# A change to a kernel

A Trainium2 kernel in raw Bass. Each change is traced through the code before it is run; then its result is given, and at the end why.

## The inputs

From the reference program:

~~~python
D_MODEL = 1024
BATCH = 1
SEQ = 512
DEPTH = 1
CTX_LEN = 256
GRID_W = 64
GDN_HEADS = 4
GDN_HEAD_DIM = 128
GDN_WIDTH = GDN_HEADS * GDN_HEAD_DIM
CONV_W = 5
CHUNK = 64
ROPE_BASE = 10000.0
NA_HEADS = 8
NA_HEAD_DIM = 64
NA_WIDTH = NA_HEADS * NA_HEAD_DIM
NA_ROWS = 8
NA_COLS = 16
MIX_WIDTH = GDN_WIDTH + NA_WIDTH
IN_COLS = 4 * GDN_WIDTH + 4 * GDN_HEADS + 3 * NA_WIDTH
N_EXPERTS = 16
CAPACITY_FACTOR = 2
D_EXPERT = 1024
EPS = 1e-6
DEPTH_2 = 2
N_META = 16
D_MIX = D_MODEL
D_POOL = D_MIX // 4
D_CONV = D_MIX // 4
D_RET = D_MIX - D_POOL - D_CONV
POOL_WINDOWS = (2, 4, 8, 16)
N_POOL_GROUPS = len(POOL_WINDOWS)
POOL_GROUP = D_POOL // N_POOL_GROUPS
CONV_WIDTH = 31
RET_HEADS = 4
RET_HEAD_DIM = D_RET // RET_HEADS
D_FF = ((8 * D_MODEL // 3 + 63) // 64) * 64
D_IN = D_POOL + 2 * D_CONV + 4 * D_RET
DEEPNORM_ALPHA = (2.0 * DEPTH_2) ** 0.25
DEEPNORM_BETA = (8.0 * DEPTH_2) ** -0.25
LN_EPS = 1e-5
_drawn_inputs = setup_inputs
def setup_inputs(seed=0):
    out = dict(first_inputs(seed))
    for name, value in second_inputs(seed + 1).items():
        if name != "x":
            out[name + "_2"] = value
    return out
def setup_inputs(seed=0):
    import zlib
    import numpy as np
    out = dict(_drawn_inputs(seed))
    spreads = {}
    factors = {'b_mod': 3.33,
     'norm_ffn': 2.715,
     'a_log': 3.447,
     'gdn_norm': 3.768,
     'na_rpb': 8.0,
     'pool_scale_2': 5.206,
     'conv_db_2': 8.0,
     'conv_ln_g_2': 6.159,
     'conv_ln_b_2': 8.0,
     'ret_gn_g_2': 5.336}
    for name, (base, spread) in spreads.items():
        noise = np.random.default_rng([zlib.crc32(name.encode()), seed]).standard_normal(out[name].shape)
        drawn = base * np.exp(spread * noise) if base else spread * noise
        out[name] = __import__('jax').numpy.asarray(drawn.astype(out[name].dtype))
    for name, factor in factors.items():
        out[name] = (out[name] * factor).astype(out[name].dtype)
    return out
~~~

## The kernel

This version passes the check below. Parts that the changes do not touch are left out, as marked.

~~~python
import numpy as np
import concourse.bass as bass
from concourse import mybir
from contextlib import ExitStack
F32 = mybir.dt.float32
F32R = mybir.dt.float32r
U32 = mybir.dt.uint32
ALU = mybir.AluOpType
ACT = mybir.ActivationFunctionType
AX = mybir.AxisListType
P = 128
D = 1024
DK = D // P
T, TC = 512, 256
TT, TCT, NT = T // P, TC // P, (T + TC) // P
HG, DH = 4, 128
# ... lines 17 to 27 left out
SLOT = 4096
RING = 6
RING1 = 3
NE, CAP = 16, 64
NL, NMETA = 2, 16
L = T + NMETA
LH = L // 2
# ... lines 35 to 41 left out
HALF = SLOT // 2
CW = 31
RH, RD = 4, 128
# ... lines 45 to 103 left out
        for half in range(2):
# ... lines 105 to 109 left out
        for half in range(2):
# ... lines 111 to 114 left out
    out, at = {}, 0
# ... lines 116 to 121 left out
        self.arena, self.at, self.end, self.base = arena, start, end, base
    def take(self, *shape):
        n = int(np.prod(shape))
        assert self.at + n <= self.end, (self.at, n, self.end)
        v = self.arena[:, self.at - self.base:self.at - self.base + n]
        self.at += n
        if len(shape) == 2:
            v = v.rearrange("p (a b) -> p a b", a=shape[0])
        elif len(shape) == 3:
            v = v.rearrange("p (a b c) -> p a b c", a=shape[0], b=shape[1])
        return v
# ... lines 133 to 140 left out
        at = sorted(s.num for s in self.held)
# ... lines 142 to 154 left out
def build(nc, A, out):
    with ExitStack() as ctx:
        def sem(name):
            return ctx.enter_context(nc.semaphore(name))
        TOTAL = 53100
        arena_at = -(-nc.sbuf_base // 32) * 32
        arena = nc.alloc_sbuf_tensor_at("arena", [P, TOTAL], F32, offset=arena_at)
        PS = ctx.enter_context(nc.psum_tensor("PS", [P, 8, 512], F32))
# ... lines 163 to 177 left out
def first_block(E):
    nc, A, arena, PS, slots = (E[k] for k in ("nc", "A", "arena", "PS", "slots"))
    sem = PhaseSems(nc)
# ... lines 181 to 184 left out
    B.at = RING * SLOT + HT_AT
    C = {k: tab[:, a:a + n] for k, (a, n) in o1.items()}
# ... lines 187 to 192 left out
    B.at = ht_at + DK * NT * P
# ... lines 194 to 222 left out
    S = Map(arena, RING1 * SLOT, RING * SLOT)
# ... lines 224 to 229 left out
    R = Map(arena, rest_at, E["TOTAL"])
# ... lines 231 to 233 left out
    part = Map(arena, rest_at + 2 * SLOT, E["TOTAL"]).take(2, 512)
# ... lines 235 to 249 left out
    OUTROW = [None, None, GT1, SH2, A2, GT2]
    XORD = [2, 3, 4, 5, 0, 1]
# ... lines 252 to 280 left out
    def squares(act, a, b):
        for t in range(a, b):
            nc.scalar.drain()
            nc.scalar.activation(xsq, xin[:, (t - TCT) % NT, :], ACT.Square, accum_out=ss[:, t:t + 1])
        nc.scalar.drain().then_inc(sq_done, 1)
# ... lines 286 to 294 left out
        nc.vector.tensor_tensor(dg[:, a:b, :], over(C["ident"], b - a), spread(rstd[:, a:b], P), ALU.mult).then_inc(dg_sb, 1)
# ... lines 296 to 409 left out
def attention(E, V):
    nc, A, arena, PS, slots = (E[k] for k in ("nc", "A", "arena", "PS", "slots"))
    sem = V["sem"]
    used, C, yT, sm = E["used"], V["C"], V["yT"], V["sm"]
# ... lines 414 to 416 left out
    R = Map(arena, V["rest_at"], E["TOTAL"])
# ... lines 418 to 421 left out
    S = Map(arena, V["ctx_at"] + SLOT, RING * SLOT)
    BIASN, SCN = 2, 3
    W = TC + KEYS
    bias = S.take(BIASN, 2 * W)
# ... lines 426 to 439 left out
    OUTROW, part, part_late, sel, nffn, shT, a1T = (V[k] for k in ("OUTROW", "part", "part_late", "sel", "nffn", "shT", "a1T"))
    mod_ps, mod_sb, part_sb, m_used, tab_in, nffn_in = (V[k] for k in ("mod_ps", "mod_sb", "part_sb", "m_used", "tab_in", "nffn_in"))
    squares, root, diagonal, turned_half, XORD = (V[k] for k in ("squares", "root", "diagonal", "turned_half", "XORD"))
# ... lines 443 to 464 left out
        return nc.scalar.activation(o, i, ACT.Identity, bias=shT[:, k, x:x + 1], scale=a1T[:, k, x:x + 1])
# ... lines 466 to 481 left out
        u, half = TT + c, int(done is tr_a)
# ... lines 483 to 488 left out
    with nc.Block("na_project") as block:
# ... lines 490 to 506 left out
        def _(pe):
            def mod_row(g):
                first, second = mod_step(g)
# ... lines 510 to 516 left out
            def mod_piece(g):
                first, second = mod_step(g)
# ... lines 519 to 597 left out
        def _(dve):
# ... lines 599 to 611 left out
            for g in range(len(groups)):
# ... lines 613 to 621 left out
                first, second = mod_step(g)
# ... lines 623 to 675 left out
    sem = attend_sem
# ... lines 677 to 692 left out
    with nc.Block("na_attend") as block:
        @block.sync
        def _(sp):
            V["sem"].clear(sp)
# ... lines 697 to 735 left out
                            last = nc.tensor.transpose(turned(e)[:, t * P:(t + 1) * P], sc[:, j % SCN, e * W + t * P:e * W + (t + 1) * P], C["ident"])
# ... lines 737 to 756 left out
        def _(dve):
            for i in range(N + LAG + 2):
                if i < N:
# ... lines 760 to 763 left out
                    for e in range(2):
                        nc.vector.tensor_tensor_reduce(out=sc[:, i % SCN, e * W:(e + 1) * W], in0=scores(i, e), in1=bias[:, i % BIASN, e * W:(e + 1) * W],
                                                       scale=-1.0, scalar=3e38, op0=ALU.add, op1=ALU.min,
                                                       accum_out=nmx[:, 2 * (i % 4) + e:2 * (i % 4) + e + 1]).then_inc(sc_neg, 1)
# ... lines 768 to 825 left out
    V["sem"].release()
# ... lines 827 to 832 left out
def delta_rule(E, V):
    nc, A, arena, PS, slots = (E[k] for k in ("nc", "A", "arena", "PS", "slots"))
    sem = PhaseSems(nc)
    used, C, yT, sm = E["used"], V["C"], V["yT"], V["sm"]
# ... lines 837 to 840 left out
    R = Map(arena, V["rest_at"], E["TOTAL"])
    ktok, qT, kT = R.take(NT, 512), R.take(HG, T), R.take(HG, NT * P)
    sq = R.take(2, 512)
    S = Map(arena, RING1 * SLOT, RING * SLOT)
# ... lines 845 to 863 left out
        sem(x) for x in ("tk_ps", "tk_sb", "sq_sb", "ss_sb", "nrm_ready", "nrm_sqrt", "tok_ready", "pad_zero"))
# ... lines 865 to 946 left out
    (d_ps, ad_ps, kk_ps, lt_ps, a_ps, x_ps, xt_ps, ks_ps, qk_ps, qs_ps, vn_ps, o_ps, ds_ps) = ([sem(f"{x}{d}") for d in range(2)] for x in (
        "d_ps", "ad_ps", "kk_ps", "lt_ps", "a_ps", "x_ps", "xt_ps", "ks_ps", "qk_psd", "qs_ps", "vn_ps", "o_psd", "ds_ps"))
# ... lines 949 to 1031 left out
                nc.tensor.matmul(dst, C["ident"][r, r], C["ident"][r, r], start=True, stop=False)
# ... lines 1033 to 1073 left out
    def query_squares(act, t):
        for h in range(HG):
            last = nc.scalar.activation(abT[:, h * P:(h + 1) * P], qtok[:, t, h * P:(h + 1) * P], ACT.Square,
                                        accum_out=q_squares[:, 4 * t + h:4 * t + h + 1])
# ... lines 1078 to 1133 left out
                        last = nc.tensor.transpose(PS[:, 4 + u % 4, m * P:(m + 1) * P], src, C["ident"])
# ... lines 1135 to 1532 left out
                    last = nc.tensor.transpose(PS[:, FBANK[t], h * P:(h + 1) * P], o_at[t][:, h * P:(h + 1) * P], C["ident"])
# ... lines 1534 to 1648 left out
def experts(E, V):
    nc, A, arena, PS, slots = (E[k] for k in ("nc", "A", "arena", "PS", "slots"))
    sem = PhaseSems(nc)
    used, arrived, C, yT, sm = E["used"], E["arrived"], V["C"], V["yT"], V["sm"]
    GT1, A2, SH2, GT2 = V["GT1"], V["A2"], V["SH2"], V["GT2"]
    chunk_wait = V["chunk_wait"]
    R = Map(arena, V["rest_at"], E["TOTAL"])
    x1, h2 = R.take(TT, D), R.take(TT, D)
    rounded, yT_at = V["rounded"], V["rest_at"] - DK * T
    def plain(name, at, *shape):
        n = int(np.prod(shape))
        return nc.alloc_sbuf_tensor_at(name, [P, n], F32, offset=E["arena_at"] + 4 * at)[:, :].rearrange("p (a n) -> p a n", a=shape[0])
    ht_end = V["ht_at"] + DK * NT * P
    S = Map(arena, -(-(RING * SLOT + sum(offsets(table1())[0]["fold"])) // 8) * 8, ht_end)
    pieces = [S.take(DK // 2, 512) for _ in range(3)] + [yT[:, 4:DK, :]]
    y_hi, y_lo = (rounded(f"out_y_{x}", S.at + (2 * i - 6) * HALF // 2, DK, 2 * P) for i, x in enumerate(("hi", "lo")))
# ... lines 1665 to 1700 left out
        sem(x) for x in ("ht_ps", "ht_sb", "lg_ps", "lg_ready", "aff_e", "aff_done", "aft_ps", "aft_sb", "code_done",
                         "ct_ps", "code_zero"))
    def load_expert_chunk(sp, n, s):
        sp.dma_start(slots[s], A["wts"][bass.ds(W1N + RING * n + s, 1), :, :].rearrange("a p n -> (a p) n")).then_inc(arrived[s], 16)
    with nc.Block("route") as block:
# ... lines 1706 to 1764 left out
                        last = nc.tensor.transpose(PS[:, 4 * half + t, i * P:(i + 1) * P], h2[:, t, k * P:(k + 1) * P], C["ident"])
# ... lines 1766 to 1797 left out
                last = nc.tensor.transpose(PS[0:NE, 5, t * P:(t + 1) * P], aff[:, t, :], C["ident"])
            last.then_inc(aft_ps, 1)
            for _ in range(15):
                nc.tensor.matmul(PS[:, 7, :], C["ident"], h2T[:, 0, :], start=True, stop=True)
            pe.wait_ge(code_done, 1)
            for t in range(TT):
                last = nc.tensor.transpose(PS[:, 6, t * P:(t + 1) * P], code[:, t * P:(t + 1) * P], C["ident"])
            last.then_inc(ct_ps, 1)
        @block.scalar
        def _(act):
            def squares(n):
                act.wait_ge(x1_done, n + 1)
                nc.scalar.activation(sqs, x1[:, YORD[n], :], ACT.Square, accum_out=ss[:, n:n + 1])
                nc.scalar.drain().then_inc(ss_done, 1)
# ... lines 1812 to 1822 left out
            for hf in range(OUTC):
                for x in range(4):
                    nc.scalar.activation(out_part(out_hi[hf], x), out_raw(hf, x), ACT.Copy).then_inc(oh_a, 1)
                nc.scalar.activation(of_tile(y_hi, 1 - hf), of_tile(yT, 1 - hf), ACT.Copy).then_inc(yh_a, 1)
# ... lines 1827 to 1842 left out
        def _(dve):
# ... lines 1844 to 1867 left out
            def tile_low(t):
                dve.wait_ge(yh_a, 2 - t)
                nc.vector.tensor_tensor(of_tile(y_lo, t), of_tile(yT, t), of_tile(y_hi, t).bitcast(F32), ALU.subtract).then_inc(yl_v, 1)
# ... lines 1871 to 1916 left out
    xe_ps, xe_v, xe_a, gu_ps, hs_sb, hid_sb, hd_ps, hd_v, hd_a, ye_ps, ye_sb, cb_ps, cb_sb = (sem(x) for x in (
        "xe_ps", "xe_v", "xe_a", "gu_ps", "hs_sb", "hid_sb", "hd_ps", "hd_v", "hd_a", "ye_ps", "ye_sb", "cb_ps", "cb_sb"))
    gu_mid, ye_mid, oh_sb = sem("gu_mid"), sem("ye_mid"), sem("oh_sb")
    ow_sb, wt_ps, wc_sb = sem("ow_sb"), sem("wt_ps"), sem("wc_sb")
    yh_sb, yl_sb = sem("yh_sb"), sem("yl_sb")
    NP = NE // 2
    CBANK = (0, 1, 6, 7)
# ... lines 1924 to 1936 stand in the diff
    shift, total, mean, scale, low_term = (S0.take(TT) for _ in range(5))
    S0.at = -(-S0.at // 8) * 8
# ... lines 1939 to 1945 stand in the diff
        body(0)
        with eng.Fori(1, NP - 1) as i:
            body(i)
        body(NP - 1, last=True)
    with nc.Block("experts") as block:
        @block.sync
        def _(sp):
            def gate_up_used(i, s):
                sp.wait_ge(gu_ps if s % 2 else gu_mid, 4 * i + (s // 2 + 1))
            def first_round(i, s):
                if s < 2:
                    sp.wait_ge(gu_ps if s % 2 else gu_mid, 4 * i)
                else:
                    sp.wait_ge(ye_ps if s % 2 else ye_mid, 2 * i - (2 - s // 2))
                load_expert_chunk(sp, 2 * i, s)
            def second_round(i, slots_of):
# ... lines 1962 to 1967 stand in the diff
            for s in (RING - 2, RING - 1):
                gate_up_used(0, s)
                load_expert_chunk(sp, 2, s)
# ... lines 1971 to 1990 stand in the diff
            pool.wait_ge(mt_sb, 1)
            pool.wait_ge(ye_ps, 2 * NP)
            nc.gpsimd.tensor_copy(res[:, :, 0:NMETA], meta_turned)
        @block.tensor
        def _(pe):
# ... lines 1996 to 2007 left out
            def gate_up(i, j):
                for half in range(2):
                    for k in range(DK):
# ... lines 2011 to 2019 left out
                        if k % 4 == 3:
                            last.then_inc(gu_ps if k > 3 else gu_mid, 1)
# ... lines 2022 to 2034 left out
                    last = nc.tensor.transpose(PS[:, 2, t * P:(t + 1) * P], ow[:, t, :], C["ident"])
# ... lines 2036 to 2041 left out
                        last = nc.tensor.transpose(PS[:, 6 + half, f * P:(f + 1) * P], hid[:, c:c + P], C["ident"])
# ... lines 2043 to 2055 left out
            def turned_meta():
                pe.wait_ge(mt_nz, 1)
                for k in range(DK):
                    last = nc.tensor.transpose(PS[:, 3, k * NMETA:(k + 1) * NMETA], meta[:, k * P:(k + 1) * P], C["ident"][0:NMETA, 0:NMETA])
                last.then_inc(mt_ps, 1)
# ... lines 2061 to 2091 left out
                if last:
                    turned_meta()
                down(i, last)
            gather(0)
# ... lines 2096 to 2105 stand in the diff
            def second_rows(i):
# ... lines 2107 to 2112 stand in the diff
                        act.wait_ge(gu_ps, 4 * i + (2 * j + half + 1))
# ... lines 2114 to 2140 stand in the diff
                nc.scalar.activation(scale[:, 2 * n:2 * n + 2], scale[:, 2 * n:2 * n + 2], ACT.Sqrt).then_inc(sd_sb, 1)
            def first_split(x):
                act.wait_ge(arrived[0], 16 * (base[0] + NE + 1))
                at = slice(x * D, (x + 1) * D)
# ... lines 2145 to 2150 stand in the diff
            squares(1, 1)
            squares(1, 2)
            deviation(0)
            squares(1, 3)
            deviation(1)
        @block.vector
        def _(dve):
# ... lines 2158 to 2177 left out
            def combined(i, cs=range(2 * TT)):
                for c in cs:
                    t, half = divmod(c, 2)
                    dve.wait_ge(cb_ps, 8 * i + (c + 1))
# ... lines 2182 to 2187 stand in the diff
                for j in range(2):
                    (a, b) = OWN[j]
                    for half in range(2):
                        lo, hi = half * 512, (half + 1) * 512
                        dve.wait_ge(hs_sb, 4 * i + (2 * j + half + 1))
# ... lines 2193 to 2201 stand in the diff
                turned_weights(i)
                if last:
                    meta_features()
                for half in range(2):
# ... lines 2206 to 2214 stand in the diff
            def low_rows(i, half):
# ... lines 2216 to 2238 stand in the diff
                nc.vector.scalar_tensor_tensor(total, total, 1.0 / D, shift, ALU.mult, ALU.add)
                nc.vector.drain()
                nc.vector.tensor_tensor(total, total, total, ALU.mult)
            def normed(n):
                two = slice(2 * n, 2 * n + 2)
                dve.wait_ge(wq_sb, TT + 2 * n + 2)
                nc.vector.tensor_tensor(scale[:, two], w_sq[:, 0, two], w_sq[:, 1, two], ALU.add)
                nc.vector.tensor_tensor(low_term[:, two], x_sq[:, 0, two], x_sq[:, 1, two], ALU.add)
# ... lines 2247 to 2254 left out
                for t in (2 * n, 2 * n + 1):
                    nc.vector.tensor_scalar(xw[:, t, :], xw[:, t, :], mean[:, t:t + 1], scale[:, t:t + 1], ALU.subtract, ALU.mult).then_inc(nz_sb, 1)
            def meta_normed():
                dve.wait_ge(meta_in, 16)
                dve.wait_ge(xe_ps, 2 * NP)
                nc.vector.reduce_sum(meta_sum, meta, AX.X)
                nc.vector.drain()
                nc.vector.tensor_scalar(meta_mean, meta_sum, 1.0 / D, None, ALU.mult)
                nc.vector.drain()
                nc.vector.tensor_scalar(meta, meta, meta_mean, None, ALU.subtract)
                nc.vector.drain()
                nc.vector.tensor_tensor_reduce(out=xw[0:NMETA, 0, :], in0=meta, in1=meta, scale=1.0, scalar=0.0, op0=ALU.mult, op1=ALU.add, accum_out=meta_sq)
                nc.vector.drain()
                nc.vector.tensor_scalar(meta_scale, meta_sq, 1.0 / D, LN_EPS, ALU.mult, ALU.add).then_inc(mt_va, 1)
                dve.wait_ge(mt_sd, 1)
                nc.vector.reciprocal(meta_scale, meta_scale)
                nc.vector.drain()
                nc.vector.tensor_scalar(meta, meta, meta_scale, None, ALU.mult).then_inc(mt_nz, 1)
            def meta_features():
                dve.wait_ge(mt_ps, 1)
                dve.wait_ge(in_ld, 32)
                to = meta_turned
                nc.vector.tensor_tensor(to, PS[:, 3, 0:DK * NMETA].rearrange("p (k n) -> p k n", k=DK), spread(lnin[:, 0:DK], NMETA), ALU.mult)
                nc.vector.drain()
                nc.vector.tensor_tensor(to, to, spread(lnin[:, DK:], NMETA), ALU.add).then_inc(mt_sb, 1)
            nc.vector.drain().then_inc(cb_sb, 4)
            first_rows(0)
            each_pair(dve, pair)
# ... lines 2283 to 2288 left out
CSIZE, PIECES, FIRST_ITEM = [], [], []
# ... lines 2290 to 2292 left out
    at = 0
# ... lines 2294 to 2309 left out
for kind in ("ffn", "mixer", "ffn"):
# ... lines 2311 to 2327 left out
S_MIX = S_FFN
# ... lines 2329 to 2332 left out
PARS, NPAR = offsets({k: np.zeros((1, n)) for k, n in [
    ("ln_g", 24), ("ln_b", 24), ("pool_scale", 2), ("conv_db", 2), ("conv_g", 2), ("conv_b", 2), ("gn", 4), ("dw", 2 * CW),
    ("pool_w", 2 * P), ("pw", 2 * 256)]})
def second_block(E):
    nc, A, PS, arrived = (E[k] for k in ("nc", "A", "PS", "arrived"))
# ... lines 2338 to 2340 left out
    sem = E["sem"]
    o2, n2 = offsets(table2())
    B, tab, res, lnin = E["high_map"], E["tab2"], E["res"], E["lnin"]
    C = {k: tab[:, a:a + n] for k, (a, n) in o2.items()}
# ... lines 2345 to 2349 left out
    B.at = -(-B.at // 8) * 8
    h_at = B.at
    B.take(2, DK, L)
    h_hi, h_lo = f32r("h_hi", h_at, DK, L), f32r("h_lo", h_at + DK * L, DK, L)
    par = B.take(NPAR)
    pr = {k: par[:, a:a + n] for k, (a, n) in PARS.items()}
    B.at = -(-B.at // 8) * 8
# ... lines 2357 to 2365 left out
    QN = L // 4
# ... lines 2367 to 2376 left out
    qT, kT, sg, v = M3.take(RH, L), M3.take(RH, L), M3.take(RH, L), M3.take(5, 512)
# ... lines 2378 to 2382 left out
    y_hi, y_lo = h_hi, h_lo
    def halves(ap):
        return ap.rearrange("p (a n) -> p a n", a=2)
    def bank(b, h=None):
        return PS[:, b:b + 2, 0:LH] if h is None else PS[:, b + h, 0:LH]
    def final(l, w):
        return l == NL - 1 and w == 1
    def toks(ap, fin):
        return ap[:, NMETA:] if fin else halves(ap)
    def sums(b, fin):
        return PS[:, b, :] if fin else bank(b)
    def part(ap, h):
        return ap if h is None else ap[:, h * LH:(h + 1) * LH]
    class Sig:
        def __init__(self, name, per, first=0, held=None):
# ... lines 2398 to 2401 left out
        def __init__(self, name, per, first=0):
# ... lines 2403 to 2409 left out
    NU_LN = len(UNITS)
# ... lines 2411 to 2443 left out
    def quads(b, at, x, first, last, mean="mean_d", js=range(4)):
        for j in js:
            mm = nc.tensor.matmul(PS[32 * j:32 * j + 32, b, at:at + QN], C[mean][:, 0:32], x[:, j * QN:(j + 1) * QN], start=first, stop=last)
        return mm
    def spread_quads(b, q):
        for j in range(4):
            mm = nc.tensor.matmul(PS[:, b + j // 2, j % 2 * QN:(j % 2 + 1) * QN], C["pick"][:, j * P:(j + 1) * P], q, start=True, stop=True)
        return mm
    def spread_half(b, q, h):
        r = slice(64 * h, 64 * h + 64)
        for j in (2 * h, 2 * h + 1):
            mm = nc.tensor.matmul(PS[:, b, j % 2 * QN:(j % 2 + 1) * QN], C["pick"][r, j * P:(j + 1) * P], q[r, :], start=True, stop=True)
# ... lines 2456 to 2493 left out
        for kind, k in LN_WORK.get(at, ()):
# ... lines 2495 to 2621 left out
    def ln_act(act, l, uu, split):
        shift = ln_shift(l, uu)
# ... lines 2624 to 2686 left out
        nc.scalar.activation(ashift, shift, ACT.Copy, scale=ALPHA)
# ... lines 2688 to 2703 left out
    def first_features(dve):
        for k in range(DK):
            nc.vector.tensor_scalar(res[:, k, NMETA:], PS[:, k, :], lnin[:, k:k + 1], lnin[:, DK + k:DK + k + 1], ALU.mult, ALU.add).then_inc(ln_n.sem, 1)
        for k in range(DK):
            ln_h.wait(dve, None, 0, k + 1)
            nc.vector.tensor_tensor(h_lo[:, k, :], res[:, k, :], h_hi[:, k, :].bitcast(F32), ALU.subtract).then_inc(ln_lp.sem, 1)
# ... lines 2710 to 2714 left out
    def first_high(act):
        for k in range(DK):
            ln_n.wait(act, None, 0, k + 1)
            nc.scalar.activation(h_hi[:, k, :], res[:, k, :], ACT.Copy).then_inc(ln_h.sem, 1)
        nc.scalar.drain().then_inc(ln_h.sem, DK)
        nc.scalar.activation(ashift, lnin[:, 0:DK], ACT.Copy, scale=0.0)
    def scale_res(act, l, uu, ks=range(DK)):
        nc.scalar.drain()
        for k in ks:
            nc.scalar.activation(res[:, k, :], res[:, k, :], ACT.Identity, scale=ALPHA, bias=ashift[:, k:k + 1]).then_inc(ah_sb.sem, 1)
# ... lines 2725 to 2728 left out
    def landed(eng, l, c):
        eng.wait_ge(arrived[c % RAW], 16 * (base + c // RAW + 1) if l is None else
                    l * (16 * LAYC // RAW) + 16 * (base + c // RAW + 1))
    def piece(i):
        c, at, n, e, x = PIECES[i % NS]
# ... lines 2734 to 2742 left out
        c, raw, hi, _ = piece(i)
# ... lines 2744 to 2755 left out
        _, raw, hi, lo = piece(i)
# ... lines 2757 to 2765 left out
        _, raw, hi, lo = piece(i)
# ... lines 2767 to 2773 left out
        c, at, _, _, _ = PIECES[FIRST_ITEM[f]]
        return c, [slots[c % RAW][:, at + ITEM * x:at + ITEM * (x + 1)] for x in range(4)]
    def weight_sum_1(dve, l, f):
# ... lines 2777 to 2781 left out
        elif l:
# ... lines 2783 to 2797 left out
        ws_sb.wait(dve, l, 4 * f + 3)
        nc.vector.tensor_tensor(a12, a12, a11, ALU.subtract).then_inc(ws_sb.sem, 1)
    LAST_DOWN = [w * S_FFN2 + S_FFN - DK + m for w in range(2) for m in range(DK)]
# ... lines 2801 to 2806 stand in the diff
            if fin:
                mm = nc.tensor.matmul(PS[:, b, :], w[wi], x[xi][:, NMETA:], **ends)
                continue
            for h in hs:
                mm = nc.tensor.matmul(bank(b, h), w[wi], halves(x[xi])[:, h, :], **ends)
        return mm
    STACKED = ((0, 0), (0, 1))
    def first_three(pe, l, uu, i, fin=False):
        def each(z, wi, h, x, first, last):
            if fin:
                lo, hi = max(h * LH, NMETA), (h + 1) * LH
                return nc.tensor.matmul(PS[:, 2 * z, lo - NMETA:hi - NMETA], wts[z][wi][:, k * P:(k + 1) * P], x[:, lo:hi], start=first, stop=last)
            return nc.tensor.matmul(bank(2 * z, h), wts[z][wi][:, k * P:(k + 1) * P], part(x, h), start=first, stop=last)
# ... lines 2820 to 2845 left out
        hi, ends = [piece(i + z)[2] for z in range(3)], []
# ... lines 2847 to 2903 left out
    def hidden_sums_high(act, l, w, fin):
        for n, x in enumerate(SUM_ORDER):
            ks, ts = in_hidden(x, fin)
# ... lines 2907 to 2913 left out
    def hidden_sums_low(dve, l, w, fin):
        for n, x in enumerate(SUM_ORDER):
            ks, ts = in_hidden(x, fin)
# ... lines 2917 to 2923 left out
    def seven_pe(pe, l, w, g, f0, f, fin):
# ... lines 2925 to 2934 left out
        for i, (b, of) in enumerate(((x, (0, 0)), (z, (4, 0)), (x, 2), (y, 3), (x, 1), (y, 4), (x, (4, 1)))):
# ... lines 2936 to 2939 left out
            wt = [v.rearrange("p (k n) -> p k n", n=P) for v in weights(pe, l, FIRST_ITEM[s] + i)]
            for k in range(4):
                if isinstance(of, tuple):
                    ts = tokens_of(of[1], fin)
                    xs = h_hi[:, of[0] + k, ts], h_lo[:, of[0] + k, ts]
                else:
                    ks, ts = in_hidden(of, fin)
# ... lines 2947 to 2951 left out
    def ffn_pe(pe, l, w):
        i = w * S_FFN2
        fin = final(l, w)
        for g, (f0, nf) in enumerate(GROUPS):
            d0 = w * DN + g * DK
            for f in range(f0, f0 + nf):
# ... lines 2958 to 2964 left out
                for z in range(2 if f < FT - 1 else 1):
                    if (f, z) < (1, 1):
                        continue
                    wt = [x.rearrange("p (k n) -> p k n", k=DK) for x in weights(pe, l, i + z)]
# ... lines 2969 to 2978 left out
            for m, h in units:
                wt = [x.rearrange("p (f n) -> p f n", f=nf, n=P) for x in weights(pe, l, i + m)]
# ... lines 2981 to 3005 left out
        fin = final(l, w)
# ... lines 3007 to 3110 left out
        fin = final(l, w)
# ... lines 3112 to 3232 left out
    NU = len(units)
    u_ps, u_a, u_v = Sig("u_ps", NU), Sig("u_a", count["a"]), Sig("u_v", count["v"])
    def made(eng, l, kind, t):
        u_ps.wait(eng, l, place[kind, t] + 1)
    def taken(eng, l, kind, t):
        e, n = done[place[kind, t]]
        (u_a if e == "a" else u_v).wait(eng, l, n)
# ... lines 3240 to 3243 left out
    gq_sb, gv_ps, ge, gr, gi, gb_ps, gz, gy_sb = (Sig(x, RH) for x in (
        "gq_sb", "gv_ps", "ge", "gr", "gi", "gb_ps", "gz", "gy_sb"))
    vc_sb = Sig("vc_sb", 10)
    wo_ps, wo_sb = Sig("wo_ps", NU_LN), Sig("wo_sb", NU_LN)
    yh_sb, yl_p, yl_v = Sig("yh_sb", DK), Sig("yl_p", DK - 1), Sig("yl_v", 1)
    S_OUT = S_MIX + len(in_pieces)
# ... lines 3250 to 3256 left out
    OUT_BANK = [0, 4] + [0, 2] * 3
# ... lines 3258 to 3272 left out
    def mix_pe(pe, l):
        for w, (kind, t, _) in enumerate(units):
# ... lines 3275 to 3281 left out
            if (kind, t) in where:
                i, j = where[kind, t]
                if j == 0 and kind != "xp":
                    wt = weights(pe, l, S_MIX + i)
# ... lines 3286 to 3302 left out
            elif kind == "cb":
                ci.wait(pe, l, 1)
                last = spread_quads(b, mstat[2])
            elif kind == "pw":
                pw = pr["pw"].rearrange("p (k n) -> p k n", k=2)
                for x in range(2):
                    cs_sb.wait(pe, l, x + 1)
                    for h in range(2):
                        last = nc.tensor.matmul(bank(b, h), pw[:, x, t * P:(t + 1) * P], halves(acc[:, x, :])[:, h, :], start=(x == 0), stop=(x == 1))
            elif kind == "v":
                s = KEY_AT[t % 5]
                for k in range(DK):
                    for n, (wi, xi) in enumerate([(0, 0), (1, 0), (0, 1)]):
                        last = nc.tensor.matmul(PS[:, b, 0:256], (h_hi, h_lo)[xi][:, k, s:s + P],
                                                wt[wi].rearrange("p (k n) -> p k n", k=DK)[:, k, :],
                                                start=(k == 0 and n == 0), stop=(k == DK - 1 and n == 2))
# ... lines 3319 to 3325 stand in the diff
            for g, parts in enumerate(KEYS):
                if h:
                    st_sb.wait(pe, l, 4 * (h - 1) + g + 1)
                else:
                    taken(pe, l, *(("pw", 1), ("pool", 0))[g // 2])
                for i, lo, hi, c in parts:
                    s = KEY_AT[i]
                    last = nc.tensor.matmul(PS[:, g, c:c + hi - lo], kT[:, h, s:s + P], qT[:, h, lo:hi], start=True, stop=True)
                last.then_inc(st_ps.sem, 1)
        def values(h):
# ... lines 3336 to 3342 left out
            for hf in range(2):
                lo, hi = hf * LH, (hf + 1) * LH
                parts = [i for i, s in enumerate(SEEN_AT) if s < hi]
                for i in parts:
                    a = max(SEEN_AT[i], lo)
                    c = KEY_COL[i] + a - SEEN_AT[i]
                    last = nc.tensor.matmul(PS[:, 4 + hf, a - lo:LH], v[:, i, h * P:(h + 1) * P], sT[h % 2][:, c:c + hi - a],
# ... lines 3350 to 3359 left out
        def out_part(m, ks):
            wt = [x.rearrange("p (m k n) -> p m k n", m=2, k=DK)[:, m % 2] for x in weights(pe, l, S_OUT + m // 2)]
            for k in ks:
                if m < 2:
                    if k < DK - 1:
# ... lines 3365 to 3371 stand in the diff
        values(0)
        scores(2)
        taken(pe, l, "pw", 0)
# ... lines 3375 to 3398 left out
                    last.then_inc(wo_ps.sem, 1)
        for m, h in UNITS[2:]:
            wo_sb.wait(pe, l, UNITS.index((m - 2, h)) + 1 if (m - 2, h) in UNITS else m - 1)
# ... lines 3402 to 3409 stand in the diff
        scale_res(act, l, 0)
        nc.scalar.drain()
        xz_sb.wait(act, l, 1)
        for w, (kind, t, e) in enumerate(units):
# ... lines 3414 to 3421 left out
            if (kind, t) == ("g", 0):
                for x in range(2):
                    cv_sb.wait(act, l, x + 1)
                    nc.scalar.activation(halves(acc[:, x, :]), conv_acc(x), ACT.Copy).then_inc(ac_sb.sem, 1)
            if kind == "cm":
                for x in range(2):
                    cc_sb.wait(act, l, x + 1)
                    nc.scalar.activation(csq[:, x, :], acc[:, x, :], ACT.Square).then_inc(cq_sb.sem, 1)
            elif kind == "cq":
                taken(act, l, "cq", 0)
                nc.scalar.activation(mstat[2], mstat[2], ACT.Sqrt).then_inc(cr.sem, 1)
            elif kind == "cb":
                for x in range(2):
                    cn_sb.wait(act, l, x + 1)
                    nc.scalar.activation(acc[:, x, :], acc[:, x, :], ACT.Silu, scale=pr["conv_g"][:, x:x + 1], bias=pr["conv_b"][:, x:x + 1]).then_inc(cs_sb.sem, 1)
            if e != "a":
                continue
            made(act, l, kind, t)
            if kind == "xp":
                nc.scalar.activation(halves(xp[:, t, 16:]), bank(b), ACT.Copy).then_inc(u_a.sem, 1)
# ... lines 3442 to 3448 stand in the diff
                    nc.scalar.activation(v[:, t % 5, at:at + P], PS[:, b, P * x:P * x + P], ACT.Copy,
                                         accum_out=vsum[:, 2 * t + x:2 * t + x + 1])
                nc.scalar.drain().then_inc(u_a.sem, 1)
            elif kind == "pw":
                nc.scalar.activation(halves(u[:, t, 0:L]), bank(b), ACT.Copy).then_inc(u_a.sem, 1)
            else:
                nc.scalar.activation(halves(yp[:, t, :]), bank(b), ACT.Copy, scale=pr["pool_scale"][:, t:t + 1]).then_inc(u_a.sem, 1)
        def head_out(h):
# ... lines 3457 to 3459 left out
            nc.scalar.activation(halves(sq2[h % 2]), PS[:, 4:6, 0:LH], ACT.Square).then_inc(gq_sb.sem, 1)
            nc.scalar.activation(halves(qT[:, h, :]), PS[:, 4:6, 0:LH], ACT.Copy).then_inc(ro_sb.sem, 1)
        def group_root(h):
            ge.wait(act, l, h + 1)
            nc.scalar.activation(mstat[h % 2], mstat[h % 2], ACT.Sqrt).then_inc(gr.sem, 1)
        def mixed_hi(k):
            if k >= 4:
                gy_sb.wait(act, l, k - 3)
            nc.scalar.activation(y_hi[:, k, :], ymix[k], ACT.Copy).then_inc(yh_sb.sem, 1)
# ... lines 3469 to 3485 left out
    def mix_pool(pool, l):
# ... lines 3487 to 3514 left out
        def mixed_lo(k):
            yh_sb.wait(pool, l, k + 1)
            nc.gpsimd.tensor_tensor(y_lo[:, k, :], ymix[k], y_hi[:, k, :].bitcast(F32), ALU.subtract).then_inc(yl_p.sem, 1)
# ... lines 3518 to 3526 left out
    def mix_dve(dve, l):
# ... lines 3528 to 3541 left out
        def gated(t):
            taken(dve, l, "cg", t)
            nc.vector.tensor_tensor(halves(u[:, t, CW - 1:]), halves(acc[:, t, :]), bank(unit_bank("ca", t)), ALU.mult).then_inc(u_v.sem, 1)
# ... lines 3545 to 3573 left out
        for t in range(2):
            nc.vector.tensor_tensor(halves(acc[:, t, :]), halves(acc[:, t, :]), bank(b), ALU.subtract).then_inc(cc_sb.sem, 1)
# ... lines 3576 to 3582 left out
        for t in range(2):
            nc.vector.tensor_tensor(halves(acc[:, t, :]), halves(acc[:, t, :]), bank(b), ALU.mult).then_inc(cn_sb.sem, 1)
        nc.vector.drain().then_inc(u_v.sem, 1)
        def decayed(h, groups):
            span = L + P // 2 - NMETA
# ... lines 3588 to 3590 left out
            for g in groups:
                st_ps.wait(dve, l, 4 * h + g + 1)
                for i, lo, hi, c in KEYS[g]:
                    at, y = KEY_COL[i] + lo - SEEN_AT[i], lo - (SEEN_AT[i] if i else NMETA - P // 2)
# ... lines 3595 to 3600 left out
        def group_inverse(h):
            gr.wait(dve, l, h + 1)
            nc.vector.reciprocal(mstat[h % 2], mstat[h % 2]).then_inc(gi.sem, 1)
        def group_scale(h):
# ... lines 3605 to 3611 stand in the diff
        decayed(2, range(4))
        group_eps(0)
        decayed(3, range(2))
        group_inverse(0)
# ... lines 3616 to 3624 left out
        group_inverse(3)
        group_scale(3)
        yh_sb.wait(dve, l, DK)
        nc.vector.tensor_tensor(y_lo[:, DK - 1, :], ymix[DK - 1], y_hi[:, DK - 1, :].bitcast(F32), ALU.subtract).then_inc(yl_v.sem, 1)
# ... lines 3629 to 3639 stand in the diff
    def turned(t, k, b):
        s = NMETA + t * P
        return nc.tensor.transpose(PS[:, b + t, k % 4 * P:(k % 4 + 1) * P], hT[:, k, s:s + P], C["ident"])
# ... lines 3643 to 3645 left out
    with nc.Block("layers") as block:
        @block.sync
        def _(sp):
            for n in range(RAW, NL * LAYC):
# ... lines 3650 to 3653 left out
                sp.dma_start(slots[n % RAW][:, 0:sz], A["wts"][W1N + WEN + n, :, 0:sz]).then_inc(arrived[n % RAW], 16)
# ... lines 3655 to 3663 left out
        def _(pe):
# ... lines 3665 to 3670 left out
            for k in range(4):
                ln_f.wait(pe, NL - 1, 2, k + 1)
# ... lines 3673 to 3676 left out
            ln_n.wait(pe, NL - 1, 2, DK)
            for k in range(4, DK):
                ln_f.wait(pe, NL - 1, 2, k + 1)
# ... lines 3680 to 3721 left out
def lay_out_rest(f, w):
# ... lines 3723 to 3738 left out
    for l in range(NL):
        at = W1N + WEN + LAYC * l
        for kind, name in enumerate(("ffn1", "ffn2")):
# ... lines 3742 to 3758 left out
        wi = f["w_in_2"][l]
# ... lines 3760 to 3815 left out
        at = toe[:, :, NCOL * t:NCOL * (t + 1), KCOL[t]:KCOL[t] + KEYS // ROWS][:, rel]
# ... lines 3817 to 3839 left out
~~~

## The check

Each version is built for the chip and then run in the instruction-level simulator with its race detector on. The run must end, and the outputs must be finite and agree with the reference within bounds. A version can fail by a data race, a semaphore race, a deadlock, NaN or inf, wrong values, a read of memory that it has not written, or a refusal by the build. The simulator fills memory that was never written with NaN and refuses most reads of bytes that still belong to an earlier tile. The race detector takes semaphore waits and drains, with what follows from them, as order. Queue order serves between TensorE's matmuls and transposes, except in the row-tile case below; on another engine it does not order a compute instruction's write after an earlier compute instruction's read, whatever the distance. It also counts as data races, when nothing orders them, two engines on one PSUM bank and 32-partition quadrant, reads included; two matmuls from different row tiles of one tiling mode into one bank and quadrant; and two Pool instructions in which different Q7 cores both read or both write the same 16 partitions, the cores being counted from each operand's start partition. A wait on an engine's compute instruction covers its earlier compute instructions. Most reads of SBUF or PSUM bytes last written under another tensor's name are refused, padding included.

## Change 1, to the kernel above

~~~diff
--- before.py
+++ after.py
@@ -1924,13 +1924,13 @@
     LO, HI = (0, CAP), (CAP, 2 * CAP)
     GATE, UP = [HI, LO], [LO, HI]
     OWN = [LO, HI]
-    fn_in, meta_in, in_ld = sem("fn_in"), sem("meta_in"), sem("in_ld")
+    fn_in, meta_in, in_ld, id_in = sem("fn_in"), sem("meta_in"), sem("in_ld"), sem("id_in")
     mt_va, mt_sd, mt_nz, mt_ps, mt_sb = (sem(x) for x in ("mt_va", "mt_sd", "mt_nz", "mt_ps", "mt_sb"))
     xw_sb, ns_sb, xq_sb, wq_sb, va_sb, sd_sb, nz_sb, xt_ps = (sem(x) for x in (
         "xw_sb", "ns_sb", "xq_sb", "wq_sb", "va_sb", "sd_sb", "nz_sb", "xt_ps"))
     tab2, res, lnin = E["tab2"], E["res"], E["lnin"]
     xw = h2
-    fn_row = plain("fn_row", yT_at + 4 * 512, 1, D)[:, 0, :]
+    fn_row = plain("fn_row", S.at - 2 * 512, 1, D)[:, 0, :]
     meta = plain("meta_rows", yT_at + 6 * 512, 1, D)[0:NMETA, 0, :]
     S0 = Map(arena, R.at - 512, R.at)
     w_sum, x_sq, w_sq = S0.take(2, TT), S0.take(2, TT), S0.take(2, TT)
@@ -1939,7 +1939,10 @@
     meta_turned = plain("meta_turned", S0.at, DK, NMETA)
     S0.take(DK * NMETA)
     meta_sum, meta_sq, meta_mean, meta_scale = (S0.take(1)[0:NMETA] for _ in range(4))
-    spare = plain("spare", yT_at + 512, 1, 512)[:, 0, :]
+    spare = [plain(f"spare{x}", yT_at + (1 + 3 * x) * 512, 1, 512)[:, 0, :] for x in range(2)]
+    S0.at = -(-S0.at // 8) * 8
+    ident2 = plain("ident2", S0.at, 1, P)[:, 0, :]
+    S0.take(P)
     E["w_hi"], E["w_lo"] = (rounded(x, RAW * SLOT + 2 * HALF * i, 1, 2 * HALF)[:, 0, :] for i, x in enumerate(("w_hi", "w_lo")))
     E["w_h"] = E["sem"]("w_h")
     def each_pair(eng, body):
@@ -1962,6 +1965,7 @@
                 for s in slots_of:
                     gate_up_used(i, s)
                     load_expert_chunk(sp, 2 * i + 1, s)
+            sp.dma_start(fn_row, A["final_norm"].partition_broadcast(P)).then_inc(fn_in, 16)
             second_round(0, range(RING - 2))
             first_round(1, 0)
             first_round(1, 1)
@@ -1971,20 +1975,19 @@
             first_round(1, 2)
             first_round(1, 3)
             second_round(1, range(RING))
+            sp.dma_start(meta, A["meta"]).then_inc(meta_in, 16)
+            sp.dma_start(ident2, A["tab2"][:, 0:P]).then_inc(id_in, 16)
             with sp.Fori(2, NP) as i:
                 for s in range(RING):
                     first_round(i, s)
                 second_round(i, range(RING))
             sp.wait_ge(xe_ps, 2 * NP)
+            sp.dma_start(lnin, A["ln_in"]).then_inc(in_ld, 16)
             sp.dma_start(tab2[:, P:], A["tab2"][:, P:]).then_inc(in_ld, 16)
-            sp.wait_ge(gu_ps, 4 * NP)
-            sp.dma_start(meta, A["meta"]).then_inc(meta_in, 16)
-            sp.dma_start(lnin, A["ln_in"]).then_inc(in_ld, 16)
-            sp.dma_start(fn_row, A["final_norm"].partition_broadcast(P)).then_inc(fn_in, 16)
+            sp.wait_ge(mt_ps, 1)
+            sp.dma_start(tab2[:, 0:P], A["tab2"][:, 0:P]).then_inc(in_ld, 16)
             for s in range(RAW):
                 sp.dma_start(E["low"][:, s * SLOT:(s + 1) * SLOT], A["wts"][W1N + WEN + s, :, :]).then_inc(arrived[s], 16)
-            sp.wait_ge(xt_ps, TT)
-            sp.dma_start(tab2[:, 0:P], A["tab2"][:, 0:P]).then_inc(in_ld, 16)
             sp.wait_ge(in_ld, 48)
         @block.gpsimd
         def _(pool):
@@ -2096,10 +2099,11 @@
             each_pair(pe, pair)
             last_combine(1)
             pe.wait_ge(cb_sb, 8 * NP + 4)
+            pe.wait_ge(id_in, 16)
             for t in range(TT):
                 pe.wait_ge(nz_sb, t + 1)
                 for k in range(DK):
-                    last = nc.tensor.transpose(PS[:, k, t * P:(t + 1) * P], xw[:, t, k * P:(k + 1) * P], C["ident"])
+                    last = nc.tensor.transpose(PS[:, k, t * P:(t + 1) * P], xw[:, t, k * P:(k + 1) * P], ident2)
                 last.then_inc(xt_ps, 1)
         @block.scalar
         def _(act):
@@ -2107,6 +2111,9 @@
                 act.wait_ge(xe_ps, 2 * i + 2)
                 nc.scalar.activation(xe[:, 4:8, :].rearrange("p k n -> p (k n)"), PS[:, 1, :], ACT.Copy).then_inc(xe_a, 1)
             def pair(i, last=False):
+                if last:
+                    act.wait_ge(mt_va, 1)
+                    nc.scalar.activation(meta_scale, meta_scale, ACT.Sqrt).then_inc(mt_sd, 1)
                 for j in range(2):
                     (a, b), (c, d) = GATE[j], OWN[j]
                     for half in range(2):
@@ -2114,27 +2121,25 @@
                         nc.scalar.activation(hs[c:d, half * 512:(half + 1) * 512], PS[a:b, 2 + 2 * j + half, :],
                                              ACT.Silu).then_inc(hs_sb, 1)
                 if last:
-                    act.wait_ge(mt_va, 1)
-                    nc.scalar.activation(meta_scale, meta_scale, ACT.Sqrt).then_inc(mt_sd, 1)
+                    nc.scalar.activation(meta_sq, meta_scale, ACT.Sqrt)
                 else:
                     second_rows(i + 1)
                 act.wait_ge(hd_ps, 2 * i + 2)
                 nc.scalar.activation(hidT[:, 4:8, :].rearrange("p k n -> p (k n)"), PS[:, 7, :], ACT.Copy).then_inc(hd_a, 1)
                 for half in range(2):
                     if last and half:
-                        for t in range(TT):
+                        for t in range(TT - 1):
                             squares(0, t)
                     act.wait_ge(ye_sb, 2 * i + (half + 1))
                     lo, hi = half * 512, (half + 1) * 512
                     nc.scalar.activation(ye_hi[:, lo:hi], ye[:, lo:hi], ACT.Copy).then_inc(yh_sb, 1)
             def squares(half, t):
                 lo, hi = half * 512, (half + 1) * 512
-                if half == 0 and t == 0:
-                    act.wait_ge(ns_sb, 1)
+                if half == 0:
+                    act.wait_ge(ns_sb, t + 1)
                 act.wait_ge(xw_sb, 4 * half + t + 1)
-                nc.scalar.activation(spare, x1[:, t, lo:hi], ACT.Square, accum_out=x_sq[:, half, t:t + 1])
-                nc.scalar.drain()
-                nc.scalar.activation(spare, xw[:, t, lo:hi], ACT.Square, bias=shift[:, t:t + 1], accum_out=w_sq[:, half, t:t + 1])
+                nc.scalar.activation(spare[0], x1[:, t, lo:hi], ACT.Square, accum_out=x_sq[:, half, t:t + 1])
+                nc.scalar.activation(spare[1], xw[:, t, lo:hi], ACT.Square, bias=shift[:, t:t + 1], accum_out=w_sq[:, half, t:t + 1])
                 nc.scalar.drain().then_inc(wq_sb, 1)
             def deviation(n):
                 act.wait_ge(va_sb, n + 1)
@@ -2145,6 +2150,7 @@
                 nc.scalar.activation(E["w_hi"][:, at], E["low"][:, at], ACT.Copy).then_inc(E["w_h"], 1)
             second_rows(0)
             each_pair(act, pair)
+            squares(0, TT - 1)
             for x in range(3):
                 first_split(x)
             squares(1, 0)
@@ -2182,6 +2188,8 @@
                     x = x1[:, t, half * 512:(half + 1) * 512]
                     nc.vector.tensor_tensor(x, x, PS[:, CBANK[c % 4], :], ALU.add).then_inc(cb_sb, 1)
             def pair(i, last=False):
+                if last:
+                    meta_normed()
                 own_weights(i)
                 if not last:
                     next_onehot(i)
@@ -2193,9 +2201,7 @@
                         nc.vector.tensor_tensor(hid[a:b, lo:hi], hs[a:b, lo:hi], PS[a:b, 2 + 2 * j + half, :], ALU.mult).then_inc(hid_sb, 1)
                     if j == 0 and (not isinstance(i, int) or i):
                         combined(i - 1)
-                if last:
-                    meta_normed()
-                else:
+                if not last:
                     first_rows(i + 1)
                 dve.wait_ge(hd_ps, 2 * i + 1)
                 nc.vector.tensor_copy(hidT[:, 0:4, :].rearrange("p k n -> p (k n)"), PS[:, 6, :]).then_inc(hd_v, 1)
@@ -2206,9 +2212,15 @@
                     dve.wait_ge(ye_ps, 2 * i + (half + 1))
                     lo, hi = half * 512, (half + 1) * 512
                     nc.vector.scalar_tensor_tensor(ye[:, lo:hi], PS[:, 6 + half, :], slot_aff, GT2[:, lo:hi], ALU.mult, ALU.mult).then_inc(ye_sb, 1)
-                    if last:
-                        low_rows(i, half)
-                        last_combined(half)
+                    if last and half:
+                        last_combined(0, (TT - 1,))
+                        low_rows(i, 1)
+                        last_combined(1, range(TT))
+                        last_sums()
+                    elif last:
+                        low_rows(i, 0)
+                        dve.wait_ge(fn_in, 16)
+                        last_combined(0, range(TT - 1))
                 if not last:
                     for half in range(2):
                         low_rows(i, half)
@@ -2216,23 +2228,22 @@
                 dve.wait_ge(yh_sb, 2 * i + (half + 1))
                 lo, hi = half * 512, (half + 1) * 512
                 nc.vector.tensor_tensor(ye_lo[:, lo:hi], ye[:, lo:hi], ye_hi[:, lo:hi].bitcast(F32), ALU.subtract).then_inc(yl_sb, 1)
-            def last_combined(half):
+            def last_combined(half, ts):
                 lo, hi = half * 512, (half + 1) * 512
                 n = 8 * (NP - 1) + 4 * half
-                if not half:
-                    dve.wait_ge(fn_in, 16)
-                for t in range(TT):
+                for t in ts:
                     dve.wait_ge(cb_ps, n + t + 1)
                     x = x1[:, t, lo:hi]
                     nc.vector.tensor_tensor(x, x, PS[:, 4 * half + t, :], ALU.add).then_inc(cb_sb, 1)
                     dve.wait_ge(cb_sb, n + 4 + t + 1)
                     nc.vector.tensor_tensor_reduce(out=xw[:, t, lo:hi], in0=x, in1=fn_row[:, lo:hi], scale=1.0, scalar=0.0, op0=ALU.mult, op1=ALU.add,
                                                    accum_out=w_sum[:, half, t:t + 1]).then_inc(xw_sb, 1)
-                if not half:
-                    dve.wait_ge(xw_sb, TT)
-                    nc.vector.tensor_scalar(shift, w_sum[:, 0, :], -2.0 / D, None, ALU.mult).then_inc(ns_sb, 1)
-                    return
+                    if not half:
+                        dve.wait_ge(xw_sb, t + 1)
+                        nc.vector.tensor_scalar(shift[:, t:t + 1], w_sum[:, 0, t:t + 1], -2.0 / D, None, ALU.mult).then_inc(ns_sb, 1)
+            def last_sums():
                 dve.wait_ge(xw_sb, 2 * TT)
+                dve.wait_ge(ns_sb, TT)
                 nc.vector.tensor_tensor(total, w_sum[:, 0, :], w_sum[:, 1, :], ALU.add)
                 nc.vector.drain()
                 nc.vector.tensor_scalar(mean, total, 1.0 / D, None, ALU.mult)
@@ -2801,6 +2812,15 @@
     def weights(pe, l, i):
         low_done(pe, l, i)
         return piece(i)[2:]
+    def last_layer(l):
+        return l == NL - 1
+    def half_tokens(h, fin):
+        return slice(NMETA if fin and h == 0 else h * LH, (h + 1) * LH)
+    def half_product(b, w, x, h, first, last):
+        ts = half_tokens(h, True)
+        for i, (wi, xi) in enumerate(((0, 0), (0, 1), (1, 0))):
+            mm = nc.tensor.matmul(PS[:, b + h, ts.start - h * LH:LH], w[wi], x[xi][:, ts], start=(first and i == 0), stop=(last and i == 2))
+        return mm
     def product(b, w, x, first, last, fin=False, hs=range(2), pairs=((0, 0), (0, 1), (1, 0))):
         for i, (wi, xi) in enumerate(pairs):
             ends = dict(start=(first and i == 0), stop=(last and i == len(pairs) - 1))
@@ -3319,7 +3339,7 @@
             else:
                 for k in range(DK):
                     at = j * D + k * P
-                    last = product(b, [x[:, at:at + P] for x in wt], (h_hi[:, k, :], h_lo[:, k, :]), k == 0, k == DK - 1)
+                    last = product(b, [x[:, at:at + P] for x in wt], (h_hi[:, k, :], h_lo[:, k, :]), k == 0, k == DK - 1, fin=last_layer(l) and kind == "g")
             last.then_inc(u_ps.sem, 1)
         def scores(h):
             kq_sb.wait(pe, l, 2 * h + 2)
@@ -3365,7 +3385,7 @@
                         yl_p.wait(pe, l, k + 1)
                     else:
                         yl_v.wait(pe, l, 1)
-                last = product(OUT_BANK[m], [x[:, k, :] for x in wt], (y_hi[:, k, :], y_lo[:, k, :]), k == 0, k == DK - 1)
+                last = product(OUT_BANK[m], [x[:, k, :] for x in wt], (y_hi[:, k, :], y_lo[:, k, :]), k == 0, k == DK - 1, fin=last_layer(l))
             return last
         scores(0)
         scores(1)
@@ -3402,8 +3422,11 @@
             j, part_of = (S_OUT + 1, m % 2) if m < 4 else (S_OUT + m - 2, 0)
             wt = [x.rearrange("p (m k n) -> p m k n", k=DK, n=P) for x in weights(pe, l, j)]
             for k in range(DK):
-                last = product(OUT_BANK[m], [x[:, part_of, k, :] for x in wt], (y_hi[:, k, :], y_lo[:, k, :]), k == 0, k == DK - 1, False,
-                               range(2) if h is None else (h,))
+                ws, ys = [x[:, part_of, k, :] for x in wt], (y_hi[:, k, :], y_lo[:, k, :])
+                if last_layer(l) and h is not None:
+                    last = half_product(OUT_BANK[m], ws, ys, h, k == 0, k == DK - 1)
+                else:
+                    last = product(OUT_BANK[m], ws, ys, k == 0, k == DK - 1, last_layer(l), range(2) if h is None else (h,))
                 ln_half_pe(pe, l, 1, HOOKS.get((m, h, k), ()))
             last.then_inc(wo_ps.sem, 1)
     def mix_act(act, l):
@@ -3442,7 +3465,7 @@
             elif kind == "cg":
                 nc.scalar.activation(halves(acc[:, t, :]), bank(b), ACT.Sigmoid).then_inc(u_a.sem, 1)
             elif kind == "g":
-                nc.scalar.activation(halves(sg[:, t, :]), bank(b), ACT.Silu).then_inc(u_a.sem, 1)
+                nc.scalar.activation(toks(sg[:, t, :], last_layer(l)), sums(b, last_layer(l)), ACT.Silu).then_inc(u_a.sem, 1)
             elif kind == "v":
                 for x in range(2):
                     at = 256 * (t // 5) + P * x
@@ -3605,7 +3628,8 @@
             gb_ps.wait(dve, l, h + 1)
             nc.vector.tensor_tensor(halves(qT[:, h, :]), halves(qT[:, h, :]), bank(GN_BANK[h]), ALU.mult).then_inc(gz.sem, 1)
             nc.vector.drain()
-            nc.vector.scalar_tensor_tensor(qT[:, h, :], qT[:, h, :], pr["gn"][:, h:h + 1], sg[:, h, :], ALU.mult, ALU.mult).then_inc(gy_sb.sem, 1)
+            x = toks(qT[:, h, :], last_layer(l))
+            nc.vector.scalar_tensor_tensor(x, x, pr["gn"][:, h:h + 1], toks(sg[:, h, :], last_layer(l)), ALU.mult, ALU.mult).then_inc(gy_sb.sem, 1)
         kq_sb.wait(dve, l, 2 * RH)
         decayed(0, range(4))
         decayed(1, range(4))
@@ -3629,11 +3653,14 @@
         def evacuate(m, h=None):
             wo_ps.wait(dve, l, UNITS.index((m, h)) + 1)
             ah_sb.wait(dve, l, DK + m + 1)
+            fin = last_layer(l)
             if h is None:
-                nc.vector.tensor_tensor(halves(res[:, m, :]), halves(res[:, m, :]), bank(OUT_BANK[m]), ALU.add).then_inc(wo_sb.sem, 1)
+                x = toks(res[:, m, :], fin)
+                nc.vector.tensor_tensor(x, x, sums(OUT_BANK[m], fin), ALU.add).then_inc(wo_sb.sem, 1)
             else:
-                x = part(res[:, m, :], h)
-                nc.vector.tensor_tensor(x, x, bank(OUT_BANK[m], h), ALU.add).then_inc(wo_sb.sem, 1)
+                ts = half_tokens(h, fin)
+                x = res[:, m, ts]
+                nc.vector.tensor_tensor(x, x, PS[:, OUT_BANK[m] + h, ts.start - h * LH:LH], ALU.add).then_inc(wo_sb.sem, 1)
         ln_dve(dve, l, 1, evacuate)
     fo_ps, fo_a, fo_v, stored = sem("fo_ps"), sem("fo_a"), sem("fo_v"), sem("stored")
     ot = Map(high, g_at, E["TOTAL"], HIGH).take(TT, D)
~~~

### Trace

1. Hunks in order.
   - New semaphore `id_in`. `fn_row` moves from `yT_at + 4 * 512` to `S.at - 2 * 512`. `spare` becomes two buffers. `ident2` is taken from `S0`.
   - SP: `fn_row` is loaded at block start, and `meta` and `ident2` after pair 1. `lnin` is loaded after `xe_ps`, and `tab2[:, 0:P]` after `mt_ps` instead of after `xt_ps`. The wait on `gu_ps` 4 * NP goes.
   - PE: the final transposes use `ident2`.
   - ACT: the meta Sqrt moves to the start of the last pair, a second Sqrt into `meta_sq` is added, and `squares` is split per tile.
   - DVE: `meta_normed` moves to the start of the last pair, and `last_combined` is split by tiles with `ns_sb` per tile.
   - Second block: in the last layer the `g` units, the out projection, the gate multiply and the evacuation skip the 16 meta tokens.

2. Space in `S0`, which is 512 floats. The stats take 3 * 8 + 5 * 4 = 44, about 48 after alignment. `meta_turned` takes 128, giving 176. Four scalars give 180, aligned about 184, and `ident2` gives 312. This fits. What else occupies these floats, the yT area and the tail of `S` during the loop is in lines left out, so the early loads there cannot be settled from the print.

3. Can the last pair deadlock with `meta_normed` first? DVE waits `meta_in` 16, which SP issues after `second_round(1, ...)`, and `xe_ps` 16 with NP = 8. The eighth gather belongs to the preceding pair, as `first_rows(i + 1)` and `second_rows(i + 1)` show. DVE then signals `mt_va`, ACT at its pair start answers `mt_sd`, and DVE continues to `mt_nz`. PE needs nothing beyond that for `turned_meta`. The chain closes.

4. Does the added `activation(meta_sq, meta_scale, ACT.Sqrt)` race with DVE's `reciprocal(meta_scale, ...)`? ACT waits only on `gu_ps` up to 4 * NP in between. DVE runs `combined(i - 1)` between its two `j` trips, which suggests that PE combines between its two `gate_up` calls and waits on `cb_sb` for bank reuse. That would put the later `gu_ps` after the reciprocal. The PE body is left out, so this is probable but unproved. The write of `meta_sq` follows `mt_va`, hence DVE's read of it.

5. Split `last_combined`. For half 0, n = 56; `cb_sb` stands at 60 when the last combines start, and tile 0 waits 61, its own increment. Tiles 0 to 2 raise `xw_sb` and `ns_sb` to 3. ACT runs `squares(0, 0..2)` after waits of 1, 2, 3, then waits `ye_sb` 16. DVE produces that before tile 3, and `low_rows(i, 1)` waits `yh_sb` 16 only after it. No cycle. `last_sums` waits `xw_sb` 8 and `ns_sb` 4.

6. The drain removed between the two Squares: they write `spare[0]` and `spare[1]`, with different accumulators. The next tile's writes follow `nc.scalar.drain().then_inc(wq_sb, 1)`. This closes. `first_split` now follows `squares(0, TT - 1)`, whose `xw_sb` 4 comes after DVE waited for the final `ye_ps`. That covers the down product's reads of the slots.

7. `tab2[:, 0:P]` overwritten after `mt_ps` 1: PE is in order for these transposes, and DVE handles the hidden copy and `turned_weights` before `meta_features`. So the old identity's last visible reader is `turned_meta`, and the later transposes read `ident2` after `id_in` 16, a semaphore with one DMA. This closes on the printed lines. The removed `gu_ps` wait is replaced for the weight slots by `mt_ps`, which PE signals after the last gate and up matmuls.

8. Now the counts on `in_ld`. The consumer is unchanged: `meta_features` does `dve.wait_ge(mt_ps, 1)`, then `dve.wait_ge(in_ld, 32)`, then reads `lnin[:, 0:DK]`. Previously two DMAs, `tab2[:, P:]` and `lnin`, could be issued before that wait. The third came after `sp.wait_ge(xt_ps, TT)`, so it looked safely late.

   Now SP issues `lnin` (+16) and `tab2[:, P:]` (+16), waits `mt_ps` 1, and issues `tab2[:, 0:P]` (+16). Does anything hold the third until the first two have landed? SP has no `in_ld` wait before it; its only one is 48 at the end. `mt_ps` depends on `mt_nz`, `mt_sd`, `mt_va`, `meta_in` and `xe_ps`, and none of them waits for `lnin` or the tail of `tab2`.

9. Can the third DMA really meet the 32? The DMA page of the Trainium skill says that each participating engine posts its own increment, that completion is not FIFO per issuing engine, and that two DMAs in flight sharing a semaphore let a wait pass early. A possible sum: `tab2[:, P:]` gives 16, `lnin` gives 10, `tab2[:, 0:P]` gives 6, total 32, with `lnin` incomplete. DVE's `mt_ps` wait does not help, because the same signal releases SP's third DMA. The wait of 32 can thus be met by different increments of three unordered DMAs. In practice the first two were issued a good while earlier, so the values will usually be right, but nothing orders them.

10. Could the earlier version have had the same gap? Its third DMA needed `xt_ps` 4. That followed the normalised tiles on DVE, which follow `meta_features` and its `in_ld` 32 in DVE order. The third increment therefore could not precede the wait, and the reordering removes exactly this order.

11. Second block. `half_product` for h = 0 writes PSUM columns 16 to 264 of bank b and h = 1 columns 0 to 264 of bank b + 1; evacuation reads the same. Whole units use `PS[:, b, :]`, 512 columns, on both sides. `sg` is written and read from column 16. `qT`'s first 16 columns keep the normalised value, which is finite, so `y_hi` reads written bytes.

12. Weighing. The layout behind the early loads and the order behind `meta_sq` stay open but plausible. The one fault shown by printed lines is `in_ld`: a wait of 32 with three 16-step DMAs possibly in flight. The forecast is a semaphore race on `in_ld`; the unordered read of `lnin` is its companion effect.

Verdict before the run: it fails with a semaphore race (chance of passing: 17 in 100).

### Result

The version failed with a semaphore race.

~~~text
SemaphoreRace: DVE (I-8877) waits for semaphore $138 in_ld >= 32, which can be met by SP (I-7854) (incremented it to 16), SP (I-7855) (incremented it to 32) and also by SP (I-7855) (incremented it to 32), SP (I-7857) (incremented it to 48): on hardware the wait may pass after either.
~~~

## Trying a fix

Steps 8 to 10 found this fault: DVE's `in_ld >= 32` is met by SP's I-7854 with I-7855, or by I-7855 with I-7857, the reload of `tab2[:, 0:P]`. A repair can put that reload's increment after the first 32; an SP wait just before it does so and keeps its place.

~~~diff
--- before.py
+++ after.py
@@ -1986,4 +1986,5 @@
             sp.dma_start(tab2[:, P:], A["tab2"][:, P:]).then_inc(in_ld, 16)
             sp.wait_ge(mt_ps, 1)
+            sp.wait_ge(in_ld, 32)
             sp.dma_start(tab2[:, 0:P], A["tab2"][:, 0:P]).then_inc(in_ld, 16)
             for s in range(RAW):
~~~

Before the reload only two DMAs raise `in_ld`, so 32 means that both landed, and the third increment is ordered after those that DVE counts. The final 48 stays right, and neither early DMA waits for DVE's later work, so no cycle arises. Semaphores `id_in`, `meta_in` and `fn_in` have one DMA each. The remaining risk is a fault that this one hid: the early buffers' layout or the added read of `meta_scale`. Passing is the likelier outcome. Chance of passing: 73 in 100.

The patched version passed the check.

The pass confirms that with reload held back, the wait of 32 counts one set of increments; the patched version was not run on a chip. The patch cures the fault and keeps every line of the change. It gives up some overlap: the reload and the weight loads issued after it now wait for the first two loads to land. A separate semaphore for the reload, with its own closing wait, would have avoided that.

## Why change 1 failed

The rule comes from the message and the Trainium skill's DMA page: loads in flight on one semaphore can fill a wait with each other's engine completions, so a later increment has to come after the wait or after the increments that it counts. Before the change `sp.wait_ge(xt_ps, TT)` held the reload back until DVE's wait was over. On a chip DVE could read stale `lnin`; not run there.

The trace in hindsight. Steps 8 to 10 decided it. Step 9's example sum is false if the loads run on all 16 engines: by the DMA page an engine's increment lands only after that engine's earlier writes, so the later `tab2[:, P:]` cannot stand at 16 while the earlier `lnin` stands at 10. A sum such as `lnin` 11, `tab2[:, P:]` 11 and `tab2[:, 0:P]` 10 also makes 32 with `lnin` incomplete, so the conclusion holds.

Steps 2 and 4 rested on left-out lines, and step 4 on a guess about PE order. The patched version's pass settles for the simulator that the early loads and the added Sqrt, with its read of `meta_scale` and its write of `meta_sq`, are accepted, as it keeps both.

To carry over. When a DMA that shares a semaphore is moved earlier, check each wait below the full sum: the later increment must still come after that wait or after the increments that it counts.
